# A change to a kernel

A Trainium2 kernel in Tile. Each change is traced through the code before it is run; then its result is given, and at the end why.

## The inputs

From the reference program:

~~~python
D_MODEL = 1024
BATCH = 1
SEQ = 2048
DEPTH = 1
PLE_DIM = 256
MIX_WIDTH = D_MODEL
GDN_WIDTH = MIX_WIDTH // 2
HGRN_WIDTH = MIX_WIDTH - GDN_WIDTH
HEAD_DIM = 128
GDN_HEADS = GDN_WIDTH // HEAD_DIM
HGRN_HEADS = HGRN_WIDTH // HEAD_DIM
CONV_WIDTH = 4
GDN_CHUNK = 64
HGRN_CHUNK = 16
D_FF = 4 * D_MODEL
EPS = 1e-6
OFF_GDN_QKV = 0
OFF_GDN_Z = OFF_GDN_QKV + 3 * GDN_WIDTH
OFF_GDN_A = OFF_GDN_Z + GDN_WIDTH
OFF_GDN_B = OFF_GDN_A + GDN_HEADS
OFF_HG_F = OFF_GDN_B + GDN_HEADS
OFF_HG_I = OFF_HG_F + HGRN_WIDTH
OFF_HG_Q = OFF_HG_I + HGRN_WIDTH
OFF_HG_G = OFF_HG_Q + HGRN_WIDTH
IN_COLS = OFF_HG_G + HGRN_WIDTH
kernel_name = 'hymba_gdn_hgrn2_sandwich_ple'
_drawn_inputs = setup_inputs
def setup_inputs(seed: int = 0) -> dict:
    key = jax.random.key(seed)
    ks = jax.random.split(key, 20)
    f32 = jnp.float32
    nrm = lambda k, shape, scale: scale * jax.random.normal(k, shape, f32)
    gain = lambda k, shape: 1.0 + 0.02 * jax.random.normal(k, shape, f32)
    return {
        'x': jax.random.normal(ks[0], (BATCH, SEQ, D_MODEL), f32),
        'p': jax.random.normal(ks[1], (DEPTH, BATCH, SEQ, PLE_DIM), f32),
        'pre_mix_norm': gain(ks[2], (DEPTH, D_MODEL)),
        'w_in': nrm(ks[3], (DEPTH, D_MODEL, IN_COLS), D_MODEL ** -0.5),
        'gdn_conv': nrm(ks[4], (DEPTH, CONV_WIDTH, 3 * GDN_WIDTH), CONV_WIDTH ** -0.5),
        'gdn_a_log': jnp.log(jax.random.uniform(ks[5], (DEPTH, GDN_HEADS), f32, 1.0, 16.0)),
        'gdn_dt_bias': nrm(ks[6], (DEPTH, GDN_HEADS), 0.1),
        'gdn_norm': gain(ks[7], (DEPTH, HEAD_DIM)),
        'hgrn_lb_logits': nrm(ks[8], (DEPTH, HGRN_WIDTH), 1.0),
        'hgrn_norm': gain(ks[9], (DEPTH, HEAD_DIM)),
        'w_out': nrm(ks[10], (DEPTH, MIX_WIDTH, D_MODEL), MIX_WIDTH ** -0.5),
        'post_mix_norm': gain(ks[11], (DEPTH, D_MODEL)),
        'pre_mlp_norm': gain(ks[12], (DEPTH, D_MODEL)),
        'w_mlp_up': nrm(ks[13], (DEPTH, D_MODEL, D_FF), D_MODEL ** -0.5),
        'w_mlp_down': nrm(ks[14], (DEPTH, D_FF, D_MODEL), D_FF ** -0.5),
        'post_mlp_norm': gain(ks[15], (DEPTH, D_MODEL)),
        'w_ple_proj': nrm(ks[16], (DEPTH, PLE_DIM, D_MODEL), PLE_DIM ** -0.5),
        'ple_norm': gain(ks[17], (DEPTH, D_MODEL)),
        'w_ple_gate': nrm(ks[18], (DEPTH, D_MODEL, D_MODEL), D_MODEL ** -0.5),
    }
def setup_inputs(seed=0):
    import zlib
    import numpy as np
    out = dict(_drawn_inputs(seed))
    spreads = {}
    factors = {'gdn_a_log': 4.188,
     'gdn_dt_bias': 8.0,
     'gdn_norm': 21.2,
     'hgrn_norm': 15.867,
     'post_mix_norm': 10.544,
     'pre_mlp_norm': 14.339,
     'post_mlp_norm': 18.501,
     'ple_norm': 36.394}
    for name, (base, spread) in spreads.items():
        noise = np.random.default_rng([zlib.crc32(name.encode()), seed]).standard_normal(out[name].shape)
        drawn = base * np.exp(spread * noise) if base else spread * noise
        out[name] = __import__('jax').numpy.asarray(drawn.astype(out[name].dtype))
    for name, factor in factors.items():
        out[name] = (out[name] * factor).astype(out[name].dtype)
    return out
~~~

## The kernel

This version passes the check below. Parts that the changes do not touch are left out, as marked.

~~~python
from contextlib import ExitStack
from functools import partial
import numpy as np
import concourse.bass as bass
import concourse.tile as tile
from concourse import mybir
from concourse._compat import with_exitstack
F32 = mybir.dt.float32
F32R = mybir.dt.float32r
BF16 = mybir.dt.bfloat16
U32 = mybir.dt.uint32
AF = mybir.ActivationFunctionType
ALU = mybir.AluOpType
AX = mybir.AxisListType
PSUM = bass.MemoryType.PSUM
DRAM = bass.MemoryType.DRAM
P = 128
T = 2048
D = 1024
KD = D // P
QT = 512
NQ = T // QT
NC = QT // P
FF = 4096
PLE = 256
EPS = 1e-6
LEVELS = (1, 2, 4, 8, 16, 32, 64)
SB = 32
NB = P // SB
GR = P // (NC * NB)
GC = SB // GR
R_PREMIX, R_POSTMIX, R_PREMLP, R_POSTMLP, R_PLE = 0, 8, 16, 24, 32
R_GNORM, R_HNORM, R_LB, R_CONV = 40, 41, 42, 46
# ... lines 34 to 39 stand in the diff
OUT_STEPS = (1, 5) + tuple(range(7, 22)) + (29, 31)
OUT_LAST = (1, 5) + tuple(range(6, 19)) + (20, 24)
MLP_STEPS = (1, 7) + tuple(range(9, 27, 2))
AMID_STEPS = (1, 7) + tuple(range(12, 39, 3))
A_STEPS = ((3, 6, 7, 8, 9, 10, 12, 14) + tuple(range(16, 24)) + (24, 26, 28, 30, 32, 34, 36)
           + tuple(o for c in range(38, 54, 4) for o in (c, c + 1.5, c + 2.5))
           + (53, 55, 57, 59, 60, 61, 65, 66))
I_STEPS = (22,)
B_STEPS = (24, 26, 28, 30, 32, 34, 36, 38, 40, 42, 44, 45, 46, 48, 50, 52, 53, 54, 58, 59)
A_AHEAD = (-12, -6)
A_FIRST = (3, 7, 8, 8, 9, 10, 12, 14) + tuple(range(16, 24)) + (24, 26, 29, 32, 34, 36, 37)
A_LAST = (A_STEPS[:16] + (24, 25, 27, 28, 29, 30, 31) + tuple(range(32, 44))
# ... lines 52 to 59 stand in the diff
    c = np.zeros((P, N_CONST, P), np.float32)
    c[:, C_IDENT] = (i == j)
    c[:, C_NEG] = np.where(j <= i, 0.0, -1e30)
    c[:, C_NEG + 1] = np.where((NB - 1 - j // SB) * SB + j % SB <= i, 0.0, -1e30)
    c[:, C_UNIT] = (i % SB == GC * (j % GR) + i // SB)
    for n, s in enumerate(LEVELS):
# ... lines 66 to 72 left out
def trunk(ctx, tc, x, xT, pT, vecs, w_in, w_ab, gdn_a_log, gdn_dt_bias, w_out, w_up, w_down,
          w_ple, w_gate, consts, out):
    nc = tc.nc
    V, S, G, PE = nc.vector, nc.scalar, nc.gpsimd, nc.tensor
    cp = ctx.enter_context(tc.tile_pool(name="cp", bufs=1))
    ra = ctx.enter_context(tc.tile_pool(name="ra", bufs=10))
    wctx = ctx.enter_context(ExitStack())
    wp = wctx.enter_context(tc.tile_pool(name="wp", bufs=3, side="right"))
    st = ctx.enter_context(tc.tile_pool(name="st", bufs=2))
    sm = ctx.enter_context(tc.tile_pool(name="sm", bufs=3))
    dr = ctx.enter_context(tc.tile_pool(name="dr", bufs=1, space=DRAM))
    pm = ctx.enter_context(tc.tile_pool(name="pm", bufs=2, space=PSUM))
    def bank(name, pool=None):
        return (pool or pm).tile([P, QT], F32, tag="ps", name=name)
    def blk(c):
        return slice(c * P, (c + 1) * P)
    mixers = ctx.enter_context(ExitStack())
    pp = mixers.enter_context(tc.tile_pool(name="pp", bufs=3, space=PSUM))
    ph = pp
# ... lines 92 to 98 stand in the diff
    rows = cp.tile([N_ROWS, P], F32, name="rows")
    dec = cp.tile([4, 2], F32, name="dec")
    ident = cst[:, C_IDENT, :]
    negm = cst[:, C_NEG : C_NEG + 2, :]
    unit = cst[:, C_UNIT, :].rearrange("p (g i) -> p g i", i=SB)
    mask = [cst[:, C_MASK + n, : P if n else P // 2] for n in range(len(LEVELS))]
    cols = cp.tile([P, N_ROWS], F32, name="cols")
    ple_w = cp.tile([P, KD], F32, name="ple_w")
    def col(r):
        return cols[:, r : r + 1]
    lg = cols[:, R_LB : R_LB + 4]
    bounds = cp.tile([P, 5, 4], F32, name="bounds")
# ... lines 111 to 119 stand in the diff
        V.reciprocal(lb1, lb)
        V.tensor_tensor(lb, lb, lb1, ALU.mult)
        V.tensor_tensor(lb, lb, lb, ALU.subtract)
        V.tensor_scalar(ha, lb, -0.5, 0.5, ALU.mult, ALU.add)
        V.tensor_scalar(hna, ha, -1.0, None, ALU.mult)
        V.tensor_tensor(hb, lb, ha, ALU.add)
        S.activation(nexpa, dec[:, 0:1], AF.Exp)
        V.tensor_scalar(nexpa, nexpa, -1.0, None, ALU.mult)
    mhalf = cp.tile([P, NC], F32, name="mhalf")
    V.memset(mhalf, -0.5)
    one = cm.tile([P, P], F32, name="one")
    ones = cp.tile([P, P], F32R, name="ones")
    V.memset(one, 1.0)
    V.tensor_copy(ones, one)
    def rsqrt(v):
        G.tensor_tensor(v, v, mhalf, ALU.pow)
    def split(t, eng, raw):
        S.activation(t[:, 0], raw, AF.Copy)
        eng.tensor_tensor(t[:, 1], raw, t[:, 0], ALU.subtract)
    def weights(name, src, k=KD):
        w = wp.tile([P, 2, k, P], F32R, tag="whl", name=f"w_{name}")
        raw = wp.tile([P, k, P], F32, tag="raw", name=f"raw_{name}", bufs=2)
        nc.sync.dma_start(raw, src)
        split(w, G, raw)
# ... lines 144 to 149 left out
    def reload(key, name):
        w = wp.tile([P, 2, KD, P], F32R, tag="whl", name=f"w_{name}")
        nc.sync.dma_start(w.bitcast(F32).rearrange("p h k n -> p (h k n)"), cached[key])
        return w
    def gemm(ps, terms):
        n = len(terms)
        for i, (a, b) in enumerate(terms):
            PE.matmul(ps, a, b, start=i == 0, stop=i == n - 1)
    def project(ps, w, xt):
        terms = []
        for k, xk in enumerate(xt):
            terms += [(w[:, 0, k, :], xk[:, 0, :]), (w[:, 0, k, :], xk[:, 1, :]), (w[:, 1, k, :], xk[:, 0, :])]
        gemm(ps, terms)
    def operand(pool, src, name, scale=None, rsb=None, raw=None, stage=None):
        if raw is None:
            raw = stage.tile([P, QT], F32, tag="ld", name=f"raw_{name}", bufs=2)
            nc.sync.dma_start(raw, src)
        if scale is not None:
            V.scalar_tensor_tensor(raw, raw, scale, rsb, ALU.mult, ALU.mult)
        t = pool.tile([P, 2, QT], F32R, tag="ring", name=name)
        split(t, V, raw)
        return t
    def plain(t):
        return t[:, 1].bitcast(F32)
    def split_in_place(t):
        S.activation(t[:, 0], plain(t), AF.Copy)
        V.tensor_tensor(t[:, 1], plain(t), t[:, 0], ALU.subtract)
    pair, turns = [False], [0]
    def squares(acc, src, k, name, eng=V):
        if acc is None:
            acc = st.tile([P, QT], F32, tag="acc", name=f"acc_{name}", bufs=3)
            S.activation(acc, src, AF.Square)
        else:
            turns[0] += 1
            if pair[0] and turns[0] % 2:
                sq = st.tile([P, QT], F32, tag="late", name=f"sq_{name}_{k}")
            else:
                sq = st.tile([P, QT], F32, tag="sq", name=f"sq_{name}_{k}", bufs=1)
            S.activation(sq, src, AF.Square)
            eng.tensor_tensor(acc, acc, sq, ALU.add)
        return acc
    def spread(m, name):
        rd = dr.tile([1, QT], F32, name=f"rd_{name}")
        nc.sync.dma_start(rd.rearrange("o (p n) -> (o p) n", n=NC), m)
        return rd
    def spread_load(rd, name, pool=None, tag="rsb", bufs=2):
        rsb = (pool or st).tile([P, QT], F32, tag=tag, name=f"rsb_{name}", bufs=bufs)
        nc.sync.dma_start(rsb, rd.broadcast_to([P, QT]))
        return rsb
    def row_norm(acc, scale, eps, name):
        out = []
        for _ in norm_steps(acc, scale, eps, name, out.append):
            pass
        return out[0]
    def tok(q):
        return slice(q * QT, (q + 1) * QT)
    mixd = [[dr.tile([P, QT], F32, name=f"mixd{q}_{k}") for k in range(KD)] for q in range(NQ)]
    h1d = [[dr.tile([P, QT], F32, name=f"h1d{q}_{k}") for k in range(KD)] for q in range(NQ)]
    h2d = [[dr.tile([P, QT], F32, name=f"h2d{q}_{k}") for k in range(KD)] for q in range(NQ)]
    ed = [[dr.tile([P, QT], F32, name=f"ed{q}_{k}") for k in range(KD)] for q in range(NQ)]
    yod = {q: [dr.tile([P, QT], F32, name=f"yod{q}_{d}") for d in range(KD)] for q in (0, 2, 3)}
    ple_r = [None] * NQ
    def norm_steps(acc, scale, eps, name, done, pool=None):
        hl = st.tile([P, 2, QT], F32R, tag="hl", name=f"hl_{name}", bufs=1)
        split(hl, V, acc)
        yield
        ps = bank(f"nrm_{name}", pool or pp)
        PE.matmul(ps, ones, hl[:, 0, :], start=True, stop=False)
        PE.matmul(ps, ones, hl[:, 1, :], start=False, stop=True)
        row = acc[0:1, :]
        S.activation(row, ps[0:1, :], AF.Copy)
        sd = dr.tile([1, QT], F32, name=f"sd_{name}")
        nc.sync.dma_start(sd, row)
        yield
        m = sm.tile([P, NC], F32, tag="m", name=f"m_{name}")
        nc.sync.dma_start(m, sd.rearrange("o (p n) -> (o p) n", n=NC))
        yield
        V.tensor_scalar(m, m, scale, eps, ALU.mult, ALU.add)
        rsqrt(m)
        yield
        rd = dr.tile([1, QT], F32, name=f"rd_{name}")
        nc.sync.dma_start(rd.rearrange("o (p n) -> (o p) n", n=NC), m)
        done(rd)
    def stage_ple(i, name):
        raw = wp.tile([P, KD, P], F32, tag="raw", name=f"raw_{name}", bufs=2)
        nc.sync.dma_start(raw.rearrange("p (d k) n -> p d k n", k=2),
                          w_ple[4 * i : 4 * i + 4].rearrange("d p k n -> p d k n"))
        def ready(eng):
            w = wp.tile([P, 2, KD, P], F32R, tag="whl", name=f"w_{name}")
            for half in range(2):
                sl = slice(half * KD // 2, (half + 1) * KD // 2)
# ... lines 241 to 255 stand in the diff
        return ra if (turn[0] - 1) % 28 < 10 else second[0]
    xin = {}
    def mix_operands(q, lag=0):
        xin[q] = []
        for k in range(KD + lag):
            if k < KD:
                t = next_pool().tile([P, 2, QT], F32R, tag="ring", name=f"mixT{q}_{k}")
                nc.sync.dma_start(plain(t), mixd[q][k])
                xin[q].append(t)
# ... lines 265 to 267 left out
    order = [(int(s[0]), int(s[1])) for s in OUT_ORDER.split()]
    load_of, last_use, tile_of = [], [], []
    for j, (q, d) in enumerate(order):
        recent = [n for n in range(len(tile_of)) if tile_of[n] == d and n in load_of[-SHARE:]]
        if not recent:
            recent = [len(tile_of)]
            tile_of.append(d)
            last_use.append(j)
        load_of.append(recent[0])
# ... lines 277 to 282 left out
    def stage_out(n):
        staged_out[n] = wp.tile([P, KD, P], F32, tag="raw", name=f"raw_out{n}", bufs=2)
        nc.sync.dma_start(staged_out[n], w_out[tile_of[n]])
    def ready_out(n):
        ready[n] = wp.tile([P, 2, KD, P], F32R, tag="whl", name=f"w_out{n}")
        split(ready[n], V, staged_out.pop(n))
    def ready_halves(n):
        ready[n] = wp.tile([P, 2, KD, P], F32R, tag="whl", name=f"w_out{n}")
        raw = staged_out.pop(n)
        for sl in (slice(0, KD // 2), slice(KD // 2, KD)):
            split(ready[n][:, :, sl], V, raw[:, sl])
            yield
    clock, agenda = [0], {}
    def tick():
        for gen in agenda.pop(clock[0], ()):
            next(gen, None)
        clock[0] += 1
    def half():
        for gen in agenda.pop(clock[0] - 0.5, ()):
            next(gen, None)
# ... lines 303 to 368 stand in the diff
        def flat(t):
            return t.rearrange("p a b -> p (a b)")
        def mt(name, tag, bufs=1, shape=(P, NC, P)):
            return mp.tile(list(shape), F32, tag=tag, name=name, bufs=bufs)
        hist = mp.tile([P, 12, 3], F32, name="hist")
# ... lines 374 to 378 left out
        for t in (*um.values(), *part.values(), xt_full):
            G.memset(t, 0.0)
        state = {}
        for h in range(8):
            s0 = mp.tile([P, P], F32, tag=f"S{h}", name=f"S{h}_0", bufs=2)
            G.memset(s0, 0.0)
            state[h] = s0
        def x_scale(q):
            ss2 = sm.tile([P, 2, NC], F32, tag="ss2", name=f"ss2_x{q}")
            rows4 = x[tok(q), :].rearrange("(p c) d -> p c d", c=NC)
            halves, loaded = [(c, a) for c in range(NC) for a in range(2)], []
            for i in range(len(halves) + 1):
                if i < len(halves):
                    c, a = halves[i]
                    t = m2.tile([P, QT], F32, tag="ld", name=f"xs{q}_{c}_{a}", bufs=2)
                    nc.sync.dma_start(t, rows4[:, c, a * QT : (a + 1) * QT])
                    loaded.append(t)
                if i:
                    c, a = halves[i - 1]
                    t = loaded.pop(0)
                    S.activation(t, t, AF.Square, accum_out=ss2[:, a, c : c + 1])
                yield
            ss = sm.tile([P, NC], F32, tag="ss", name=f"ss_x{q}")
            V.tensor_tensor(ss, ss2[:, 0, :], ss2[:, 1, :], ALU.add)
            V.tensor_scalar(ss, ss, 1.0 / D, EPS, ALU.mult, ALU.add)
            rsqrt(ss)
            yield
            x_r[q] = spread(ss, f"x{q}")
        def stage(name, src, k=KD):
            raw = wp.tile([P, k, P], F32, tag="raw", name=f"raw_{name}", bufs=2)
            nc.sync.dma_start(raw, src)
            def ready():
                w = wp.tile([P, 2, k, P], F32R, tag="whl", name=f"w_{name}")
                split(w, V, raw)
# ... lines 413 to 416 left out
        def decays(ps, q):
# ... lines 418 to 427 left out
            for c in range(NC):
                V.tensor_tensor_scan(gb[0:4, blk(c)], one[0:4, :], sp[:, blk(c)], 0.0, ALU.mult, ALU.add)
# ... lines 430 to 437 left out
            ps = bank(f"ps_gb_{q}", ph)
            for c in range(NC):
                PE.transpose(ps[:, c * 36 : (c + 1) * 36], back[:, blk(c // 2)] if c % 2 else gb[:, blk(c)],
                             ident[:36, :36])
# ... lines 442 to 445 left out
        def boundary():
            w = cols[:, R_CONV : R_CONV + 36].rearrange("p (t j) -> p t j", t=3)
            V.tensor_tensor(bound, hist, w[:, 0, :, None].broadcast_to([P, 12, 3]), ALU.mult)
            for tap, n in ((1, 2), (2, 1)):
                t = sm.tile([P, 12, n], F32, tag="bt", name=f"bt{tap}", bufs=1)
                V.tensor_tensor(t, hist[:, :, tap:], w[:, tap, :, None].broadcast_to([P, 12, n]), ALU.mult)
                V.tensor_tensor(bound[:, :, :n], bound[:, :, :n], t, ALU.add)
        def conv_silu(ps, j, name, tag, bufs, back):
            acc = m2.tile([P, QT], F32, tag="tmp", name=f"acc_{name}")
# ... lines 455 to 477 left out
        def turned(src, name, pool=None):
# ... lines 479 to 486 left out
        def finish(q, h, pso, zt, extra, eps, n):
            og = st.tile([P, QT], F32, tag="late", name=f"og_{n}")
            sq = st.tile([P, QT], F32, tag="acc", name=f"osq_{n}", bufs=3)
# ... lines 490 to 496 left out
            rsb = spread_load(rd[0], n)
# ... lines 498 to 506 left out
        def gdn_mixer(q, h, live):
# ... lines 508 to 555 left out
            for c in range(0, NC, 2):
                ps = (of_h if c else of_g).rearrange("p (a b i) -> p a b i", a=2, b=2)
                for b, src in enumerate((kT, qT)):
                    for a in range(2):
                        for g in range(NB)[:: -1 if a else 1]:
                            first = slice(g * SB, P)
                            if a:
                                first = slice((NB - 1 - g) * SB, P) if b else slice(0, (g + 1) * SB)
# ... lines 564 to 588 left out
            xs = mt(f"xs_{n}", "xs", 1, (P, GC, SB))
# ... lines 590 to 619 left out
            xt = mt(f"xt_{n}", "xt", 1, (P, NC, P // 2))
# ... lines 621 to 702 left out
        def fold(dst, src, func, scale=1.0):
# ... lines 704 to 707 left out
        def hgrn_mixer(q, h, live):
# ... lines 709 to 791 left out
            s.append(mp.tile([P, P], F32, tag=f"S{4 + h}", name=f"S_{n}", bufs=2))
# ... lines 793 to 843 left out
        def at(t, gen, offsets):
            for o in offsets:
                agenda.setdefault(t + o, []).append(gen)
# ... lines 847 to 874 left out
        def early_outs():
            for j, (q, d) in enumerate(order):
                for n in range(3, len(tile_of)):
                    if ready_at(n) == j:
                        at(clock[0], ready_halves(n), (0, 1))
# ... lines 880 to 882 left out
                ps, w = bank(f"mmo_{q}_{d}"), ready[load_of[j]]
                for i in range(3 * KD):
                    k, term = i // 3, i % 3
                    PE.matmul(ps, w[:, term // 2, k, :], xin[q][k][:, term % 2, :], start=i == 0, stop=i == 3 * KD - 1)
                    if i % 4 == 3 and i + 1 < 3 * KD:
                        yield
                        while i > KD and held_y:
                            nc.sync.dma_start(*held_y.pop())
                y = m2.tile([P, QT], F32, tag="ld", name=f"yo{q}_{d}", bufs=2)
                S.activation(y, ps, AF.Copy)
                square_sums[q] = squares(square_sums[q], ps, d, f"o{q}")
                finished.append(j)
                held_y.append((yod[q][d], y))
                yield
        staged, split_w = {}, {}
        def stage_work(j):
            if j < len(works) and works[j][3] == 0:
                staged[j] = stage(works[j][0], works[j][2])
        def split_work(j):
            if j < len(works):
                split_w[j] = staged.pop(j)() if j in staged else reload(works[j][1], works[j][0])
        def keep_work(j):
            if works[j][3] == 0:
                keep(works[j][1], split_w[j])
        def load_x(q):
            rsb = spread_load(x_r[q], f"x{q}", m2, "rsx", 1)
            raws = {}
            def load(k):
                raws[k] = m2.tile([P, QT], F32, tag="ld", name=f"raw_xt{q}_{k}", bufs=2)
                nc.sync.dma_start(raws[k], xT[blk(k), tok(q)])
            def scale(k):
                V.scalar_tensor_tensor(raws[k], raws[k], col(R_PREMIX + k), rsb, ALU.mult, ALU.mult)
            def ready(k):
                t = ra.tile([P, 2, QT], F32R, tag="ring", name=f"xt{q}_{k}")
                split(t, V, raws.pop(k))
                xts[q].append(t)
            xts[q] = []
# ... lines 920 to 922 left out
            for k in (2, 4):
                t = wp.tile([P, 2, QT], F32, tag="raw", name=f"raw_xt{q}_{k}", bufs=2)
                nc.sync.dma_start(t, xT[k * P : (k + 2) * P, tok(q)].rearrange("(k p) t -> p k t", p=P))
# ... lines 926 to 939 left out
        def down_sums(g):
            a = [wp.tile([P, 2, QT], F32, tag="raw", name=f"wd{g}_{i}", bufs=2) for i in range(2)]
            for i in range(2):
                nc.sync.dma_start(a[i].rearrange("p c n -> p (c n)"), w_down[blk(g + i * FF // P // 2), :])
# ... lines 944 to 946 left out
            V.tensor_tensor(a21, a11, a21, ALU.subtract)
            yield
            V.tensor_tensor(a11, a22, a11, ALU.subtract)
            V.tensor_tensor(a12, a12, a11, ALU.subtract)
            yield
            for i, names in enumerate((("2", "3"), ("4", "1"))):
                c = dr.tile([P, 2 * QT], F32, name=f"sumd{g}_{i}")
                nc.sync.dma_start(c, a[i].rearrange("p c n -> p (c n)"))
                for k, n in enumerate(names):
                    sumd[n, g] = c, k
        per_q = SPT * (1 + 8 * 4)
        starts = [per_q * q + 5 + n * i for q, m, n in ((1, 6, 14), (2, 5, 16), (3, 5, 16)) for i in range(m)]
        for g, t in enumerate(starts):
            at(t, down_sums(g), (0, 4, 6, 10))
        for q in range(1, NQ):
# ... lines 962 to 987 stand in the diff
                        PE.matmul(ps, *terms[i], start=i == 0, stop=i == nt - 1)
                    if s == SPT - 1 and h is None:
                        at(clock[0], decays(ps, q), (0, 2, 3, 5) if q else (0, 2, 4, 7))
                    tick()
                    if s == SPT - 1 and h is not None:
                        then(ps, q, h, g, b)
            outs = early_outs()
            while clock[0] <= last or len(finished) * SPT < clock[0] - end:
                next(outs)
                half()
                next(outs)
                tick()
            outs.close()
            nc.sync.dma_start(*held_y.pop())
    pp = ctx.enter_context(tc.tile_pool(name="pq", bufs=4, space=PSUM))
    po = ctx.enter_context(tc.tile_pool(name="pr", bufs=2, space=PSUM))
    ctx.enter_context(tc.tile_pool(name="pad", bufs=1)).tile([P, 48], F32, name="pad")
    second.append(ctx.enter_context(tc.tile_pool(name="rb", bufs=18, reuse_waits="tile")))
# ... lines 1006 to 1009 left out
    def later(gen, offsets):
        for o in offsets:
            agenda.setdefault(clock[0] + o, []).append(gen)
    def mm(ps, a, b, start, stop):
# ... lines 1014 to 1016 left out
        PE.matmul(ps, a, b, start=start, stop=stop)
    def product(ps, w, xt, start=True, stop=True):
        terms = []
        for wk, xk in zip(w, xt):
            terms += [(wk[0], xk[:, 0, :]), (wk[0], xk[:, 1, :]), (wk[1], xk[:, 0, :])]
        n = len(terms)
        for i, (a, b) in enumerate(terms):
# ... lines 1024 to 1028 left out
    def late(src, name):
        t = st.tile([P, QT], F32, tag="late", name=name)
        nc.sync.dma_start(t, src)
        return t
    h1_r = [None] * NQ
    def rstd_steps(acc, scale, eps, name, done, pool=None, home=None, wait=False):
        hl = st.tile([P, 2, QT], F32R, tag="hl", name=f"hl_{name}", bufs=1)
        split(hl, V, acc)
        yield
        ps = bank(f"nrm_{name}", pool or pp)
        PE.matmul(ps, ones, hl[:, 0, :], start=True, stop=False)
        PE.matmul(ps, ones, hl[:, 1, :], start=False, stop=True)
        r = home() if home else st.tile([P, QT], F32, tag="rsb", name=f"r_{name}", bufs=2)
        t = st.tile([P, QT], F32, tag="sq", name=f"rr_{name}", bufs=1)
        V.tensor_scalar(acc, ps, scale, eps, ALU.mult, ALU.add)
        S.activation(r, acc, AF.Ln)
        S.activation(r, r, AF.Exp, scale=-0.5)
        S.activation(t, r, AF.Square)
        V.tensor_tensor(t, t, acc, ALU.mult)
# ... lines 1048 to 1051 left out
        done(r)
    def row_of(rows, q):
        def store(r):
            rows[q] = dr.tile([1, QT], F32, name=f"row{len(kept_rows)}")
            kept_rows.append(rows[q])
            nc.sync.dma_start(rows[q], r[0:1, :])
        return store
    kept_rows = []
    def residual(q, y_of, rsb, skip, gain, dst, name, sums=None):
        xk = late(skip(0), f"x{name}{q}_0")
        y = y_of(0)
        total, put = None, None
        for d in range(KD):
# ... lines 1065 to 1069 left out
            V.scalar_tensor_tensor(y, y, col(gain + d), rsb, ALU.mult, ALU.mult)
            V.tensor_tensor(y, y, xk, ALU.add)
# ... lines 1072 to 1074 left out
            xk, y = nxt, ynxt
# ... lines 1076 to 1090 left out
    def normed(q, ys, acc, skip, gain, dst, name, sums=None, pool=None):
# ... lines 1092 to 1101 left out
    def passed(q):
        rsb = spread_load(o_r[q], f"po{q}")
# ... lines 1104 to 1108 left out
        yield from rstd_steps(total, 1.0 / D, EPS, f"h{q}", row_of(h1_r, q), po, wait=True)
    def run(gen):
        for _ in gen:
# ... lines 1112 to 1130 left out
        held = []
# ... lines 1132 to 1153 left out
    def up_operands(half, rsb):
        qs = (2 * half, 2 * half + 1)
        start_operands(half)
        rsb = rsb()
# ... lines 1158 to 1192 left out
        w = wp.tile([P, 2, KD, P], F32R, tag="whl", name=f"w_u{them[0][0]}")
# ... lines 1194 to 1200 left out
    made, held = {q: [None] * KD for q in range(NQ)}, {}
# ... lines 1202 to 1215 left out
    for j, (q, d) in enumerate(order):
# ... lines 1217 to 1225 left out
            u_raw = [wp.tile([P, 2, QT], F32, tag="raw", name=f"u_raw{i}", bufs=2) for i in range(2)]
# ... lines 1227 to 1262 left out
        acc = square_sums[q] = squares(square_sums[q], ps, d, f"o{q}")
# ... lines 1264 to 1271 left out
        elif all(of != q for of, _ in order[j + 1 :]):
            later(rstd_steps(acc, 1.0 / D, EPS, f"o{q}", row_of(o_r, q), po, wait=True),
# ... lines 1274 to 1284 left out
        return bp[0 if n % 10 < 2 else 1].tile(shape, dtype, tag="blk", name=name)
# ... lines 1286 to 1293 left out
        for k, src in (("11", a1[:, :kh]), ("21", a2[:, :kh]), ("22", a2[:, kh:]), ("12", a1[:, kh:])):
# ... lines 1295 to 1319 left out
    STRASSEN_DOWN = True
# ... lines 1321 to 1342 left out
    def up(half, g, x, between, together=False):
# ... lines 1344 to 1352 left out
        for i, (w, m) in enumerate(seven):
# ... lines 1354 to 1360 left out
            if together and i == 2:
                rest = seven[2:]
# ... lines 1363 to 1404 left out
    def down_pair(half, j):
# ... lines 1406 to 1413 left out
        else:
            raw = plain(a)
            tile, at = sumd[wn, g]
# ... lines 1417 to 1426 left out
    def down(half, between):
        qs = (2 * half, 2 * half + 1)
        acc = [None, None]
# ... lines 1430 to 1437 left out
        def copies(ps, n):
            y[n] = [ytile(f"y{n}_{half}_{d}") for d in range(4)]
            for t, b in zip(y[n], ps):
                S.activation(t, b, AF.Copy)
# ... lines 1442 to 1446 left out
        for i, (wn, hn) in enumerate(DOWN):
            first = STRASSEN_DOWN or i % 2 == 0
            final = STRASSEN_DOWN or i % 2 == 1
            if first:
                odd = (i if STRASSEN_DOWN else i // 2) % 2
                ps = [bank(f"d{half}_{i}_{d}", (pm, pm, po, po)[d] if odd else pp) for d in range(4)]
            for g in range(NG):
                j = i * NG + g
                if j == 2:
                    next(stored.pop(0), None)
                ple_bank[0] = pp if odd else pm
                for gen in between.get(ND - j, ()):
                    next(gen, None)
                down_pair(half, j + LOOK)
                a, b = ring.pop((half, j))
                for d in range(4):
                    mm(ps[d], a[:, 0, blk(d)], b[:, 0, :], first and g == 0, False)
                    mm(ps[d], a[:, 0, blk(d)], b[:, 1, :], False, False)
                    mm(ps[d], a[:, 1, blk(d)], b[:, 0, :], False, final and g == NG - 1)
            if STRASSEN_DOWN:
# ... lines 1467 to 1475 left out
                elif i == 4:
                    sums(ps, "21", "22")
                    close(0, y["21"])
                    end(0, pp)
# ... lines 1480 to 1494 left out
    def gate_operands(q):
        xin[q] = []
        for k in range(KD):
# ... lines 1498 to 1500 left out
            xin[q].append(t)
            yield
    gated = {}
    def gate_weights(half, d):
# ... lines 1505 to 1509 left out
        for k in range(2):
# ... lines 1511 to 1513 left out
            split(t.rearrange("p h k n -> p h (k n)"), V, raw)
            gated[half, d].append(t)
# ... lines 1516 to 1519 left out
    nxt = {}
    gen = up_weights(0, 1, nxt)
    next(gen)
    up(0, 0, x, {2: [gen], 3: [gen]}, True)
    wctx.close()
# ... lines 1525 to 1561 stand in the diff
            if half == 0 and g == 0:
                continue
            between = {}
            if g + 1 < NG:
                nxt = {}
                gen = up_weights(half, g + 1, nxt)
# ... lines 1568 to 1577 left out
        if half == 0:
            x, nxt = {}, {}
            gen = up_weights(1, 0, x)
            between = {i: [gen] for i in range(1, 8)}
            ops = up_operands(1, lambda: [spread_load(h1_r[q], f"n{q}") for q in (2, 3)])
            for i in (ND - 4, *range(ND - 8, ND - 67, -3)):
                between.setdefault(i, []).append(ops)
# ... lines 1585 to 1591 stand in the diff
            for n, o in enumerate(ops):
                for i in range(56 - 8 * n, 56 - 8 * n - 9, -1):
                    between.setdefault(i, []).append(o)
        down(half, between)
        for v in between.values():
            for gen in v:
                run(gen)
        assert not stored
    def embedded(q, d, rsb):
        t = turn_block([P, 2, QT], F32, f"eg{q}_{d}")
        nc.sync.dma_start(t[:, 0], ed[q][d])
        V.scalar_tensor_tensor(t[:, 0], t[:, 0], ple_w[:, d : d + 1], rsb, ALU.mult, ALU.mult)
        return t
    def last_tile(q, d, w):
        t = es.pop((q, d))
        full = ytile("last")
        V.tensor_tensor(full, xin[q][d][:, 0, :], xin[q][d][:, 1, :], ALU.add)
        for a in range(2):
            sl = slice(a * QT // 2, (a + 1) * QT // 2)
            ps = bank(f"mmg_{q}_{d}_{a}", pp)[:, : QT // 2]
# ... lines 1612 to 1616 left out
            puts.append((out[blk(d), q * QT + a * QT // 2 : q * QT + (a + 1) * QT // 2], th))
            while len(puts) > 1 - a:
                nc.sync.dma_start(*puts.pop(0))
    rsb = {q: spread_load(ple_r[q], f"pg{q}", None, "acc", 3) for q in (0, 1)}
    es, puts = {(q, 0): embedded(q, 0, rsb[q]) for q in (0, 1)}, []
    for half in range(2):
        qs = (2 * half, 2 * half + 1)
# ... lines 1624 to 1626 left out
        for d in range(KD):
            w = gated.pop((half, d))
# ... lines 1629 to 1631 left out
            if d + 1 == KD and half == 0:
                rsb = {q: spread_load(ple_r[q], f"pg{q}", None, "acc", 3) for q in (2, 3)}
            for s, q in enumerate(qs):
                if (q, d) == (NQ - 1, KD - 1):
                    last_tile(q, d, w)
                    continue
                ps = bank(f"mmg_{q}_{d}", pp)
                product(ps, columns(*w), xin[q])
                nq, nd = (q, d + 1) if d + 1 < KD else (q + 2, 0)
                if nq < NQ:
                    es[nq, nd] = embedded(nq, nd, rsb[nq])
                t = es.pop((q, d))
# ... lines 1644 to 1648 left out
                puts.append((out[blk(d), tok(q)], th))
# ... lines 1650 to 1653 left out
    while agenda:
# ... lines 1655 to 1659 left out
def kernel(x, p, pre_mix_norm, w_in, gdn_conv, gdn_a_log, gdn_dt_bias, gdn_norm, hgrn_lb_logits,
# ... lines 1661 to 1663 left out
    from concourse.bass_utils import run_bass_kernel_spmd as _run
    a = np.asarray
    w = a(w_in)[0]
# ... lines 1667 to 1669 left out
    ab = np.zeros((D, P), w.dtype)
    ab[:, 0:4], ab[:, 32:36] = w[:, 2048:2052], w[:, 2052:2056]
    given = [
        ("x", a(x)[0]), ("xT", a(x)[0].T), ("pT", a(p)[0, 0].T), ("vecs", vecs),
        ("w_in", tiles(np.concatenate([w[:, :2048], w[:, 2056:]], axis=1))),
        ("w_ab", tiles(ab)[0]),
# ... lines 1676 to 1681 left out
    for name, v in given:
        v = np.ascontiguousarray(v)
        arrays[f"in_{name}_dram"] = v
        args.append(nc.dram_tensor(f"in_{name}_dram", v.shape, mybir.dt.from_np(v.dtype),
                                   kind="ExternalInput").ap())
    args.append(nc.dram_tensor("out_0_dram", (D, T), F32, kind="ExternalOutput").ap())
# ... lines 1688 to 1691 left out
~~~

## The check

Each version is built for the chip and then run in the instruction-level simulator with its race detector on. The run must end, and the outputs must be finite and agree with the reference within bounds. A version can fail by a data race, a semaphore race, a deadlock, NaN or inf, wrong values, a read of memory that it has not written, or a refusal by the build. The simulator fills memory that was never written with NaN and refuses most reads of bytes that still belong to an earlier tile. Tile gives a tile its slot at its first write; tiles of one tag take their slots in the order in which the code first writes them, while other ready work may be reordered; a deadlock over slots is found when the kernel is built.

## Change 1, to the kernel above

~~~diff
--- before.py
+++ after.py
@@ -34,6 +34,7 @@
 N_ROWS = R_CONV + 48
 C_IDENT, C_NEG, C_UNIT, C_MASK = 0, 1, 3, 4
 N_CONST = C_MASK + len(LEVELS)
+FIRST = 4
 OUT_ORDER = ("00 01 02 03 04 05 06 07 17 16 15 12 13 14 10 11 20 21 30 22 31 23 32 24 33 34 25 26 27 35 36 37")
 SHARE = 6
 TOGETHER = ((1, 7), (1, 6))
@@ -52,8 +53,8 @@
           + (44, 47, 49, 50, 51, 52, 54, 55))
 B_LAST = tuple(range(24, 34)) + (35, 36, 37, 39, 41, 42, 43, 44, 46, 47)
 LAST = 44
-EMBED_STEPS = (tuple(range(2, 14, 2)) + tuple(range(20, 32, 2)) + tuple(range(36, 48, 2)) + tuple(range(52, 60, 2))
-               + tuple(range(66, 78)))
+EMBED_STEPS = (tuple(range(2, 14)) + tuple(range(20, 32, 2)) + tuple(range(36, 48, 2)) + tuple(range(52, 60, 2))
+               + tuple(range(66, 79)))
 def constants():
     j = np.arange(P)[:, None]
     i = np.arange(P)[None, :]
@@ -92,7 +93,7 @@
     at_all = mixers.enter_context(tc.tile_pool(name="pa", bufs=1, space=PSUM)).tile([P, QT], F32, name="at_all")
     po = mixers.enter_context(tc.tile_pool(name="po", bufs=1, space=PSUM))
     of_g, of_h = (po.tile([P, QT], F32, name=f"of_{n}") for n in "gh")
-    for t in (at_all, of_g, of_h):
+    for t in (at_all, of_g):
         V.memset(t, 0.0)
     cm = mixers.enter_context(tc.tile_pool(name="cm", bufs=1))
     cst = cm.tile([P, N_CONST, P], F32, name="cst")
@@ -111,9 +112,6 @@
     lb, lb1, ha, hna, hb = (bounds[:, i] for i in range(5))
     nexpa = cp.tile([4, 1], F32, name="nexpa")
     def vectors():
-        ps = bank("ps_rows", pp)
-        PE.transpose(ps[:, :N_ROWS], rows, ident[:N_ROWS, :N_ROWS])
-        V.tensor_copy(cols, ps[:, :N_ROWS])
         V.tensor_scalar(ple_w, cols[:, R_PLE : R_PLE + KD], 0.5, None, ALU.mult)
         V.tensor_tensor(lb, lg, lg, ALU.subtract)
         S.activation(lb, lb, AF.Exp)
@@ -241,15 +239,8 @@
                 split(w[:, :, sl], eng, raw[:, sl])
             return w
         return ready
-    def embed_tile(q, d, w, pt, accs, pool, bufs):
-        ps = bank(f"mme_{q}_{d}")
-        project(ps, w[:, :, 2 * (d % 4) : 2 * (d % 4) + 2], pt)
-        e = pool.tile([P, QT], F32, tag="ld", name=f"e{q}_{d}", bufs=bufs)
-        S.activation(e, ps, AF.Copy)
-        accs[q] = squares(accs[q], ps, d, f"e{q}")
-        return lambda: nc.sync.dma_start(ed[q][d], e)
     ctx.enter_context(tc.manual_schedule(engines={mybir.EngineType.PE}))
-    x_r, xts, accs = {}, {0: []}, {0: None, 1: None}
+    x_r, xts = {}, {0: []}
     turn, second = [0], []
     def next_pool():
         turn[0] += 1
@@ -303,66 +294,113 @@
     with ExitStack() as ectx:
         es = ectx.enter_context(tc.tile_pool(name="es", bufs=1))
         with tc.manual_schedule(engines={mybir.EngineType.SP, mybir.EngineType.Activation, mybir.EngineType.DVE}):
-            ple0 = stage_ple(0, "plea0")
+            def staged_raw(name, src):
+                t = wp.tile([P, KD, P], F32, tag="raw", name=f"raw_{name}", bufs=2)
+                nc.sync.dma_start(t, src)
+                return t
+            ple = [stage_ple(0, "plea0")]
             praw = [es.tile([P, 2, QT], F32, name=f"praw{q}") for q in range(2)]
-            nc.sync.dma_start(praw[0], pT[:, tok(0)].rearrange("(k p) t -> p k t", p=P))
-            rows4 = x[tok(0), :].rearrange("(p c) d -> p c d", c=NC)
+            def load_p(q):
+                nc.sync.dma_start(praw[q], pT[:, tok(q)].rearrange("(k p) t -> p k t", p=P))
+            load_p(0)
             xs = es.tile([P, NC, D], F32, name="xs")
-            for c in range(0, NC, 2):
-                nc.sync.dma_start(xs[:, c : c + 2], rows4[:, c : c + 2])
+            for c in range(NC):
+                if c == 2:
+                    ple.append(stage_ple(1, "plea1"))
+                nc.sync.dma_start(xs[:, c], x[c * P : (c + 1) * P, :])
             nc.sync.dma_start(ident, consts[:, C_IDENT])
             nc.sync.dma_start(rows, vecs)
+            raw_ab = staged_raw("ab", w_ab)
+            xraw = es.tile([P, KD, QT], F32, name="xraw")
+            for k in range(0, KD, 2):
+                if k == 2:
+                    load_p(1)
+                nc.sync.dma_start(xraw[:, k : k + 2], xT[k * P : (k + 2) * P, tok(0)].rearrange("(k p) t -> p k t", p=P))
+            raw_first = staged_raw("first", w_in[FIRST])
             nc.sync.dma_start(dec[:, 0:1], gdn_a_log.rearrange("o h -> h o"))
             nc.sync.dma_start(dec[:, 1:2], gdn_dt_bias.rearrange("o h -> h o"))
-            nc.sync.dma_start(praw[1], pT[:, tok(1)].rearrange("(k p) t -> p k t", p=P))
-            ple1 = stage_ple(1, "plea1")
-            xraw = es.tile([P, KD, QT], F32, name="xraw")
-            def load_xraw(ks):
-                for k in ks:
-                    nc.sync.dma_start(xraw[:, k : k + 2],
-                                      xT[k * P : (k + 2) * P, tok(0)].rearrange("(k p) t -> p k t", p=P))
-            load_xraw((0, 2))
-            ple = [ple0(V), None]
-            pts = [[operand(ra, None, f"pT{q}_{k}", raw=praw[q][:, k]) for k in range(2)] for q in range(1)]
+            nc.sync.dma_start(cst[:, C_NEG:], consts[:, C_NEG:])
+            stores = []
+            def embed_out(q, d, ps):
+                e = es.tile([P, QT], F32, tag="ld", name=f"e{q}_{d}", bufs=9)
+                S.activation(e, ps, AF.Copy)
+                stores.append((ed[q][d], e))
+            def embed_terms(d, pt):
+                terms = []
+                for k, xk in enumerate(pt):
+                    w = ple[d // 4][:, :, 2 * (d % 4) + k]
+                    terms += [(w[:, 0], xk[:, 0, :]), (w[:, 0], xk[:, 1, :]), (w[:, 1], xk[:, 0, :])]
+                return terms
+            def embed_first(d):
+                ps = bank(f"mme_0_{d}", (pm, pm, pp, pp)[d % 4])
+                gemm(ps, embed_terms(d, pts[0]))
+                return ps
+            ple[0] = ple[0](V)
+            pts = [[operand(ra, None, f"pT0_{k}", raw=praw[0][:, k]) for k in range(2)]]
             ss = sm.tile([P, NC], F32, tag="ss", name="ss_x0")
-            for c in range(NC):
-                if c % 2:
-                    V.tensor_tensor(xs[:, c], xs[:, c], xs[:, c], ALU.mult)
-                    V.tensor_reduce(ss[:, c : c + 1], xs[:, c], AX.X, ALU.add)
-                else:
-                    S.activation(xs[:, c], xs[:, c], AF.Square, accum_out=ss[:, c : c + 1])
+            rest = es.tile([P, 1], F32, name="ss_rest")
+            S.activation(xs[:, 0], xs[:, 0], AF.Square, accum_out=ss[:, 0:1])
+            for d in range(2):
+                embed_out(0, d, embed_first(d))
+            S.activation(xs[:, 2], xs[:, 2], AF.Square, accum_out=ss[:, 2:3])
+            S.activation(xs[:, 3, :QT], xs[:, 3, :QT], AF.Square, accum_out=rest)
+            V.tensor_tensor(xs[:, 1], xs[:, 1], xs[:, 1], ALU.mult)
+            V.tensor_reduce(ss[:, 1:2], xs[:, 1], AX.X, ALU.add)
+            ple[1] = ple[1](V)
+            V.tensor_tensor(xs[:, 3, QT:], xs[:, 3, QT:], xs[:, 3, QT:], ALU.mult)
+            V.tensor_reduce(ss[:, 3:4], xs[:, 3, QT:], AX.X, ALU.add)
+            V.tensor_tensor(ss[:, 3:4], ss[:, 3:4], rest, ALU.add)
             V.tensor_scalar(ss, ss, 1.0 / D, EPS, ALU.mult, ALU.add)
             rsqrt(ss)
-            stores = []
-            for d in range(4):
-                stores.append(embed_tile(0, d, ple[0], pts[0], accs, es, 9))
-                if d == 1:
-                    vectors()
-            pts.append([operand(ra, None, f"pT1_{k}", raw=praw[1][:, k]) for k in range(2)])
-            ple[1] = ple1(V)
-            x_r[0] = spread(ss, "x0")
-            rsb = spread_load(x_r[0], "x0")
-            load_xraw((4, 6))
-            nc.sync.dma_start(cst[:, C_NEG:], consts[:, C_NEG:])
-            done = []
+            for d in range(2, 4):
+                embed_out(0, d, embed_first(d))
+            ps_rows = bank("ps_rows", pp)
+            PE.transpose(ps_rows[:, :N_ROWS], rows, ident[:N_ROWS, :N_ROWS])
+            V.tensor_copy(cols, ps_rows[:, :N_ROWS])
+            split_first = [wp.tile([P, 2, KD, P], F32R, tag="whl", name="w_ab0")]
+            S.activation(split_first[0][:, 0], raw_ab, AF.Copy)
+            embed_out(0, 4, embed_first(4))
+            embed_out(0, 5, embed_first(5))
+            diag = es.tile([P, NC, P], F32, name="diag")
+            V.tensor_tensor(diag, ident[:, None, :].broadcast_to([P, NC, P]), ss[:, :, None].broadcast_to([P, NC, P]),
+                            ALU.mult)
+            V.tensor_tensor(split_first[0][:, 1], raw_ab, split_first[0][:, 0], ALU.subtract)
+            sixth = embed_first(6)
+            rsb = of_h
+            for c in range(NC):
+                PE.matmul(rsb[:, blk(c)], one, diag[:, c], start=True, stop=True)
+            seventh = embed_first(7)
+            embed_out(0, 6, sixth)
             def scale_x(k):
                 if k < KD:
                     V.scalar_tensor_tensor(xraw[:, k], xraw[:, k], col(R_PREMIX + k), rsb, ALU.mult, ALU.mult)
-            def put_x():
-                k = len(xts[0])
+            scale_x(0)
+            scale_x(1)
+            ps_ab, wab = bank("mm_ab0"), split_first[0]
+            for k in range(KD):
                 xts[0].append(operand(ra, None, f"xt0_{k}", raw=xraw[:, k]))
-            for d, q in [(d, 1) for d in range(4)] + [(d, q) for d in range(4, KD) for q in range(2)]:
-                stores.append(embed_tile(q, d, ple[d // 4], pts[q], accs, es, 9))
-                stores.pop(0)()
-                if done:
-                    scale_x(len(done) - 1)
-                if len(done) > 4:
-                    put_x()
-                done.append(d)
-            while len(xts[0]) < KD:
-                put_x()
-            for f in stores:
-                f()
+                xk = xts[0][-1]
+                if k == 0:
+                    embed_out(0, 7, seventh)
+                    pts.append([operand(ra, None, f"pT1_{i}", raw=praw[1][:, i]) for i in range(2)])
+                if k == 4:
+                    split_first.append(wp.tile([P, 2, KD, P], F32R, tag="whl", name="w_first"))
+                    split(split_first[1], V, raw_first)
+                scale_x(k + 2)
+                for i, (a, b) in enumerate(((wab[:, 0, k], xk[:, 0]), (wab[:, 0, k], xk[:, 1]), (wab[:, 1, k], xk[:, 0]))):
+                    PE.matmul(ps_ab, a, b, start=k + i == 0, stop=k == KD - 1 and i == 2)
+                if k % 2 == 0:
+                    filler = bank(f"mme_1_{4 + k // 2}", pp)
+                for i, (a, b) in enumerate(embed_terms(4 + k // 2, pts[1])[3 * (k % 2) :][:3]):
+                    PE.matmul(filler, a, b, start=k % 2 == 0 and i == 0, stop=k % 2 == 1 and i == 2)
+                if k % 2:
+                    embed_out(1, 4 + k // 2, filler)
+                while len(stores) > 2:
+                    nc.sync.dma_start(*stores.pop(0))
+            vectors()
+            V.memset(of_h, 0.0)
+            for s in stores:
+                nc.sync.dma_start(*s)
     with mixers as mctx:
         mp = mctx.enter_context(tc.tile_pool(name="mp", bufs=1))
         m2 = mctx.enter_context(tc.tile_pool(name="m2", bufs=2))
@@ -962,26 +1000,22 @@
             at(per_q * (q - 1) + 30, x_scale(q), range(0, 33, 3))
             at(per_q * q, load_x(q), range(-9, 0))
             call(per_q * q, boundary)
-        for q in range(2):
-            at(0, norm_steps(accs[q], 1.0 / D, EPS, f"e{q}", partial(ple_r.__setitem__, q)),
-               [4 * q + i for i in (0, 2, 4, 5, 6)])
         with tc.manual_schedule(engines={mybir.EngineType.SP}):
-            stage_work(0)
-            stage_work(1)
-            split_work(0)
+            split_w.update(enumerate(split_first))
             stage_work(2)
-            split_work(1)
             for j, (name, key, src, q, h, then, g, b) in enumerate(works):
                 split_work(j + 2)
                 stage_work(j + 3)
                 keep_work(j)
-                ps = bank(f"mm_{name}")
+                ps = ps_ab if j == 0 else bank(f"mm_{name}")
                 w, xt = split_w.pop(j), xts[q]
                 terms = []
-                for k, xk in enumerate(xt):
+                for k, xk in enumerate(xt if j else ()):
                     terms += [(w[:, 0, k, :], xk[:, 0, :]), (w[:, 0, k, :], xk[:, 1, :]), (w[:, 1, k, :], xk[:, 0, :])]
                 nt = len(terms)
                 for s in range(SPT):
+                    if not nt:
+                        half()
                     for i in range(s * nt // SPT, (s + 1) * nt // SPT):
                         if i == (2 * s + 1) * nt // (2 * SPT):
                             half()
@@ -1525,37 +1559,46 @@
     bp.append(ctx.enter_context(tc.tile_pool(name="bp", bufs=8, side="right", reuse_waits="tile")))
     run(gen)
     x = nxt
-    def late_embedding(qs):
+    def late_embedding():
         views = lambda t: t.rearrange("p h (k n) -> p h k n", n=P)
-        w, pts = [], {q: [] for q in qs}
+        w, pts = [], {q: [] for q in (1, 2, 3)}
         def get(name, to, src):
             raw = ytile(f"raw_{name}")
             nc.sync.dma_start(raw.rearrange("p (d k n) -> p d k n", k=2, n=P) if to is w else raw, src)
             to.append(next_pool().tile([P, 2, QT], F32R, tag="ring", name=name))
             split(to[-1], V, raw)
-        for q in qs:
+        for q in pts:
             for k in range(2):
                 get(f"pT{q}_{k}", pts[q], pT[blk(k), tok(q)])
             yield
         for i in range(KD // 2):
             get(f"w_ple{i}", w, w_ple[2 * i : 2 * i + 2].rearrange("d p k n -> p d k n"))
             yield
-        accs, store = {q: None for q in qs}, None
-        for q in qs:
+        store, norm, done = None, None, {(0, d) for d in range(KD)} | {(1, d) for d in range(4, KD)}
+        for q in range(NQ):
+            acc = None
             for d in range(KD):
                 if store:
                     nc.sync.dma_start(*store)
-                ps = bank(f"mme_{q}_{d}", ple_bank[0])
-                project(ps, views(w[d // 2])[:, :, 2 * (d % 2) : 2 * (d % 2) + 2], pts[q])
+                    store = None
                 e = ytile(f"e{q}_{d}")
-                S.activation(e, ps, AF.Copy)
-                accs[q] = squares(accs[q], ps, d, f"e{q}", G)
-                store = ed[q][d], e
-                yield
+                if (q, d) in done:
+                    nc.sync.dma_start(e, ed[q][d])
+                    acc = squares(acc, e, d, f"e{q}", G)
+                else:
+                    ps = bank(f"mme_{q}_{d}", ple_bank[0])
+                    project(ps, views(w[d // 2])[:, :, 2 * (d % 2) : 2 * (d % 2) + 2], pts[q])
+                    S.activation(e, ps, AF.Copy)
+                    acc = squares(acc, ps, d, f"e{q}", G)
+                    store = ed[q][d], e
+                if (q, d) not in done or d % 2:
+                    if norm:
+                        next(norm, None)
+                    yield
+            norm = norm_steps(acc, 1.0 / D, EPS, f"e{q}", partial(ple_r.__setitem__, q), ple_bank[0])
         nc.sync.dma_start(*store)
-        for q in qs:
-            yield from norm_steps(accs[q], 1.0 / D, EPS, f"e{q}", partial(ple_r.__setitem__, q), ple_bank[0])
-            yield
+        yield from norm
+        yield
     ple_bank = [None]
     for half in range(2):
         for g in range(NG):
@@ -1585,7 +1628,7 @@
         else:
             gen = first_gates()
             between = {i: [gen] for i in (3, 1)}
-            ple = late_embedding((2, 3))
+            ple = late_embedding()
             for j in EMBED_STEPS:
                 between.setdefault(ND - j, []).append(ple)
             ops = [gate_operands(0), gate_operands(1)]
~~~

### Trace

**1. Hunks, in order.**
- Constants: `FIRST = 4`. `EMBED_STEPS` becomes 12+6+6+4+13 = 41 steps.
- `of_h` loses its early memset.
- `vectors()` loses its transpose and copy, which become `ps_rows` in line.
- `embed_tile` and `accs` go.
- Prologue rewritten: `raw` and `whl` (tags of `wp`), `ring` (`ra`, 10), es `ld` (9), `diag`, `rest`, PSUM `pm` (2), `pp` (3), `of_h`. x rows are loaded by `c*P`.
- Work loop: two early norms go, `split_w` is preset from `split_first`, and work 0 reuses `ps_ab`.
- `late_embedding`: q 1 to 3 are projected, saved tiles are reloaded, and a norm generator is advanced inside the next q's loop with `ple_bank[0]` passed at its creation.
- Caller: no arguments.

**2. Row statistic layout.** `xs[:, c]` now holds tokens `c*P+p`, so `ss[p,c]` belongs to token `c*P+p`. `diag[:, c]` is ident times `ss[:, c]`. The matmul with `one` gives `rsb[m, c*P+n] = ss[n,c]`, which is the value of token `c*P+n`. Four `start=True` groups share the `of_h` bank. The Trainium skill's PSUM page says such a start clears bits, not data, and nothing accumulates here, so all four blocks survive. Row 3 is summed as `rest` plus the second half, both written before the add. The layout agrees.

**3. Who writes `of_h` and `cols` before they are read?** The four matmuls cover all 512 columns before `scale_x(0)`. That instruction has one PSUM tensor input and one SBUF tensor input, which is legal. `V.memset(of_h, 0.0)` follows the last scale, so the mixer finds zeros. `cols` is copied before `scale_x` and `vectors()`. `ident` and `rows` are loaded earlier on SP. Closed.

**4. `raw`, two slots, SP in written order.** The tiles are plea0, plea1, ab, first. ab waits for `ple[0](V)`, whose inputs are already loaded. first waits for `ple[1](V)`. Ahead of that on ACT and DVE stand the xs squares, the pT0 split and embeds 0 and 1, all fed by DMAs in front of `raw_first`. No cycle.

**5. `whl`, three slots.** The tiles are plea0, plea1, ab0, first. first is written at k == 4 and needs plea0 released. The last reader of plea0 is `embed_first(3)`, because the fillers use d = 4 to 7 and so `ple[1]`. Closed. Later, `split_work(2)` takes plea1's slot, free after the k = 7 filler.

**6. `ring`, ten slots.** The order is pT0 ×2, xt0_0, pT1 ×2, xt0_1 to xt0_7, twelve in all. The eleventh and twelfth need pT0 slots, whose last readers are in `embed_first(7)`, issued before the k loop. Closed.

**7. Prologue PSUM and `ld`.** `pm`: 0_0, 0_1, 0_4, 0_5, ab. The ab bank needs 0_4's copy, which is earlier on ACT. `pp`: 0_2, 0_3, rows, 0_6, 0_7, 1_4, 1_5, 1_6, 1_7. 1_4 needs the rows copy, 1_5 needs `embed_out(0, 6)`, and 1_6 needs `embed_out(0, 7, seventh)` at k = 0. Each comes before its need. For `ld`, eight tiles exist at the end of k = 0 and six stores go out. The tenth tile, at k = 3, has a store already issued to wait on. Closed.

**8. Work 0.** `nt = 0`, so the inner loop is empty and `half()` runs once per `s`. `decays(ps_ab, q)` is still queued. Whether `works[1]` is `w_in[4]` stands in omitted lines and is left open.

**9. `late_embedding`: can each call's bank be had?** Call c fires at the step j listed in `EMBED_STEPS`: c1 to c12 at j = 2..13, c13 to c18 at 20, 22, .., 30. `down` computes `j = i * NG + g`. `starts` holds 6+5+5 = 16 groups and `w_down` is read at `g + 16`, so NG is 16. Steps 0 to 15 are i = 0 and 16 to 31 are i = 1.
- c1 to c3 are the three pT yields (j 2, 3, 4). c4 to c7 are the four weight yields (j 5 to 8).
- q = 0 is all in `done` and yields on odd d: c8 (j 9), c9 (10), c10 (11), c11 (12).
- c12, j = 13, i = 0: execution resumes past d = 7 and creates `norm = norm_steps(..., ple_bank[0])`. `ple_bank[0] = pp if odd else pm` gives `pm`, now fixed in the generator. q = 1, d = 0 projects into `pm`, then `next(norm)` performs only the `hl` split.
- c13, j = 20, i = 1: q = 1, d = 1 projects into `ple_bank[0]`, now `pp`. Then `next(norm)` reaches `ps = bank(f"nrm_{name}", pool or pp)` with pool = `pm`.

**10. Who holds `pm` at j = 20?** At j = 16 `down` made `ps = [bank(..., (pm, pm, po, po)[d] if odd else pp) ...]`. Two of these tiles are `pm`, and `pm` has `bufs=2` with the single tag `ps`. Both were first written at g = 0 and accumulate until `final and g == NG - 1`, at j = 31. They are read only after that. The norm bank is first written by `PE.matmul(ps, ones, hl[:, 0, :], ...)` at j = 20, so it needs one of those two slots.

**11. Can PE pass over that matmul?** `ctx.enter_context(tc.manual_schedule(engines={mybir.EngineType.PE}))` stays in force, so PE keeps its written order. The norm matmul waits for a down bank's release. That release needs the matmuls of the rest of j = 20 to 31, which stand behind the norm matmul on PE. The cycle closes. Could `po` or `pp` serve instead? The pool is named and a slot comes only from it.

**12. Did the earlier version cross such a border?** It had 2+4+16 = 22 yields before the norms, which used c23 onward: j = 44, 46, then 52. Its old step list has c1 to c6 at 2..12, c7 to c12 at 20..30, c13 to c18 at 36..46, c19 to c22 at 52..58 and c23 onward at 66..77. The first numbers in this step belong to no list; with c23 at j = 66 both norms lie in 64..79, which is i = 4 throughout, where `pm` is free of down banks. The crossing is new.

**13. Remaining places.** The new generator has 7+4+6+8+8 = 33 yields, plus 4 in the last norm and one more, 38 against 41 calls, so it finishes. The `ring` count rises by two, to ten late tiles. With sixteen gate tiles that is 26, within the 28-slot turn.

**14. Weighing.** The prologue closes in the printed lines. The e0 norm, created at j = 13 with `pm` and first using its bank at j = 20, asks for a third bank of a two-bank pool whose holders can finish only behind it on the ordered PE. This does not depend on timing, and slot cycles are found at build. The forecast is deadlock.

Verdict before the run: it deadlocks (chance of passing: 4 in 100).

### Result

The version deadlocked.

~~~text
DeadlockException: Deadlock detected!
Tile nrm_e0_23344 (needed by I-23345, InstMatmult from kernel.py::215) is waiting for a slot of tag 'ps' of pool 'pm' (bufs=2); all of that tag's slots are held by d1_1_0_23243, d1_1_1_23244.
If the tiles on a line above must be live at the same time, raise bufs= for their tag or give some of them another tag.
  line 1731, in kernel: with tile.TileContext(nc) as tc:
~~~

## Trying a fix

Steps 9 to 11 of the trace found this: `nrm_e0`, with `pm` fixed at creation, meets `d1_1_0` and `d1_1_1` on its `bufs=2`. The pool must be read when the bank is requested; e1, created at j = 30 and banked at j = 36, needs this too.

~~~diff
--- before.py
+++ after.py
@@ -208,9 +208,9 @@
     yod = {q: [dr.tile([P, QT], F32, name=f"yod{q}_{d}") for d in range(KD)] for q in (0, 2, 3)}
     ple_r = [None] * NQ
-    def norm_steps(acc, scale, eps, name, done, pool=None):
+    def norm_steps(acc, scale, eps, name, done, pool=None, current=None):
         hl = st.tile([P, 2, QT], F32R, tag="hl", name=f"hl_{name}", bufs=1)
         split(hl, V, acc)
         yield
-        ps = bank(f"nrm_{name}", pool or pp)
+        ps = bank(f"nrm_{name}", current[0] if current else pool or pp)
         PE.matmul(ps, ones, hl[:, 0, :], start=True, stop=False)
         PE.matmul(ps, ones, hl[:, 1, :], start=False, stop=True)
@@ -1596,5 +1596,7 @@
                         next(norm, None)
                     yield
-            norm = norm_steps(acc, 1.0 / D, EPS, f"e{q}", partial(ple_r.__setitem__, q), ple_bank[0])
+            def put_row(rd, q=q):
+                ple_r[q] = rd
+            norm = norm_steps(acc, 1.0 / D, EPS, f"e{q}", put_row, None, ple_bank)
         nc.sync.dma_start(*store)
         yield from norm
~~~

At j = 20 e0 now takes `pp`, and at j = 36 e1 takes `pm`, each opposite the down banks. e2 and e3 create and use their banks inside one `i`. Matmul and copy stand in one step, so no norm bank crosses a border. Other callers keep their pools, and `put_row` binds its own q. The remaining risk is a fault hidden so far: the prologue's values, the unprinted match of `w_in[FIRST]`, or a tag shared with omitted lines. Chance of passing: 79 in 100.

The patched version passed the check.

The run confirms that a pool read at the bank request removes the slot cycle; the patched version was not run on a chip. The patch cures the fault for the check. It adds no wait and gives up no part of the change. `put_row` does what the `partial` did before and plays no part in the cure. The "must" is too strong: call steps that keep each norm's creation and bank within one `i` would do too. The e1 mend was not tested alone.

## Why change 1 failed

A PSUM tile can take a slot only from the pool it names, and while all of its tag's slots there are held it waits until a holder is released. Where PE keeps its written order, a matmul that waits for such a slot must not stand in front of matmuls that every holder of its tag's slots still needs. Both halves come from the code: `bank` takes its tile from the given pool, and `tc.manual_schedule` fixes the order.

The version before the change gave its two late norms their pool at calls 23 and 28, j = 66 and 71, and they asked for their banks one call later, at j = 67 and 72. All of these lie inside i = 4 (j = 64 to 79), so the stored value never went stale.

On a chip. The build stops while the instructions are being ordered, so no program exists and nothing reaches a chip.

The trace in hindsight. Steps 9 to 11 decided it. The message confirms the waiting tile, its pool and the two holders; the steps j = 13 and j = 20 and the PE order come from the code.

Step 12 is false at "c23 onward: j = 44, 46, then 52". The old list gives c17 = 44, c18 = 46, c19 = 52 and c23 = 66. Its correction "belong to no list" is also false, since all three stand in the old list, and in the new list they are c23, c24 and c25; its c23 = 66 for the old list is right.

NG = 16 was inferred from `down_sums` and `starts`. Step 8 left `works[1]` open, and step 13's 28-slot count was not followed through the omitted lines. The patched version keeps the new prologue, so its pass supports the outcome of the checks in steps 2 to 8 for the simulator, though it does not prove each count in them.

To carry over. When a generator that takes a PSUM pool is advanced across later calls instead of run at once, compare the pool's value at creation with who holds that pool at the step where the bank is first written, especially where the pools alternate and PE keeps its written order.
